# A change to a kernel

A Trainium2 kernel in raw Bass. Each change is traced through the code before it is run; then its result is given, and at the end why.

## The inputs

From the reference program:

~~~python
D_MODEL = 1024
BATCH = 1
SEQ = 512
DEPTH = 1
MOBA_HEADS = 8
MOBA_HEAD_DIM = 64
MOBA_BLOCK = 256
MOBA_TOPK = 3
MOBA_Q_CHUNK = 32
GLA_HEADS = 4
GLA_DK = D_MODEL // 2 // GLA_HEADS
GLA_DV = D_MODEL // GLA_HEADS
GLA_GATE_RANK = 16
GLA_GATE_TAU = 16.0
GLA_CHUNK = 64
T5_BUCKETS = 32
T5_MAX_DIST = 128
D_FF = 4 * D_MODEL
EPS = 1e-6
MOBA_WIDTH = MOBA_HEADS * MOBA_HEAD_DIM
GLA_K_WIDTH = GLA_HEADS * GLA_DK
GLA_V_WIDTH = GLA_HEADS * GLA_DV
IN_SPLIT_SIZES = (MOBA_WIDTH, MOBA_WIDTH, MOBA_WIDTH,
                  GLA_K_WIDTH, GLA_K_WIDTH, GLA_V_WIDTH, GLA_GATE_RANK, GLA_V_WIDTH,
                  D_MODEL, D_MODEL)
IN_SPLIT_POINTS = tuple(sum(IN_SPLIT_SIZES[:i + 1]) for i in range(len(IN_SPLIT_SIZES) - 1))
D_IN = sum(IN_SPLIT_SIZES)
DEPTH_2 = 2
FOX_HEADS = 8
FOX_HEAD_DIM = 64
FOX_WIDTH = FOX_HEADS * FOX_HEAD_DIM
RET_HEADS = 4
RET_HEAD_DIM = 128
RET_WIDTH = RET_HEADS * RET_HEAD_DIM
MIX_WIDTH = FOX_WIDTH + RET_WIDTH
D_FF_2 = 4 * D_MODEL
def setup_inputs(seed=0):
    out = dict(first_inputs(seed))
    for name, value in second_inputs(seed + 1).items():
        if name != "x":
            out[name + "_2"] = value
    return out
def setup_inputs(seed=0):
    import zlib
    import numpy as np
    out = dict(_drawn_inputs(seed))
    spreads = {}
    factors = {'moba_q_norm_g': 8.0,
     'moba_k_norm_g': 8.0,
     'gla_gate_bias': 3.581,
     'gla_out_norm_g': 3.25,
     'ret_gn_g_2': 8.0}
    for name, (base, spread) in spreads.items():
        noise = np.random.default_rng([zlib.crc32(name.encode()), seed]).standard_normal(out[name].shape)
        drawn = base * np.exp(spread * noise) if base else spread * noise
        out[name] = jnp.asarray(drawn.astype(out[name].dtype))
    for name, factor in factors.items():
        out[name] = (out[name] * factor).astype(out[name].dtype)
    return out
~~~

## The kernel

This version passes the check below. Parts that the changes do not touch are left out, as marked.

~~~python
from contextlib import ExitStack
import numpy as np
import concourse.bass as bass
from concourse import mybir
F32 = mybir.dt.float32
F32R = mybir.dt.float32r
BF16 = mybir.dt.bfloat16
U32 = mybir.dt.uint32
ALU = mybir.AluOpType
ACT = mybir.ActivationFunctionType
AX = mybir.AxisListType
KB = 1024
S = 512
# ... lines 14 to 38 left out
def flat(ws):
    out = []
    for w in ws:
# ... lines 42 to 45 left out
        else:
            out.append(w)
# ... lines 48 to 51 left out
class Queue:
    def __init__(self, sem):
        self.sem, self.ops, self.seen = sem, [], {}
    def op(self, fn, *waits, sem=None, inc=1, signal=True):
        need = {}
        for s, v in flat(waits):
            if v > self.seen.get(s, 0):
                need[s] = max(need.get(s, 0), v)
        self.seen.update(need)
        s = (sem or self.sem) if signal else None
        if s:
            s.n += inc
        self.ops.append((list(need.items()), fn, s, inc))
        return (s, s.n) if s else None
# ... lines 66 to 72 left out
def build(nc, xT, w_in, gate_up, w_bm, w_bg, w_out, w_up, w_down, w_in2, w_out2, w_ff1, w_ff2,
          consts, params, out, vrev, cneg):
    ctx = ExitStack()
    with ctx:
# ... lines 77 to 81 left out
        PE, V, A, G, SP = (Queue(sem(n)) for n in ("s_pe", "s_dve", "s_act", "s_pool", "s_sp"))
# ... lines 83 to 103 left out
        H = at("H", g0 + 12, [128, 8, S])
        ident, blk = cst[:, 0:128], cst[:, 128:256]
# ... lines 106 to 108 left out
        banks = [ctx.enter_context(nc.psum_tensor(f"ps{i}", [128, 512], F32)) for i in range(8)]
        free = [None] * 8
# ... lines 111 to 113 left out
        def slab(src, k0, k1, c0, c1, kind):
            v = src.rearrange("(k p) c -> p k c", p=128)[:, k0:k1, c0:c1]
# ... lines 116 to 120 left out
            slabs.append([(v, nk, ncol, 0)])
            for j, c in enumerate(cuts):
                pieces.append((n, 0, c, j == len(cuts) - 1))
        def pair_cols(src, j):
            v = src.rearrange("(k p) c -> p k c", p=128)
            n = len(slabs)
            slabs.append([(v[:, :, c:c + 128], 8, 128, o) for o, c in ((0, 128 * j), (1024, 512 + 128 * j))])
            pieces.append((n, 0, (0, 8, 0, 128), False))
            pieces.append((n, 1, (0, 8, 0, 128), True))
        def cols(src, c0, c1, k0=0, k1=8):
            for c in range(c0, c1, 256):
                slab(src, k0, k1, c, min(c + 256, c1), "T")
        def values(src, c0, c1):
            for c in range(c0, c1, 512):
                for k in (0, 4):
                    slab(src, k, k + 4, c, c + 512, "V")
# ... lines 137 to 183 left out
        def prepare(low=V):
# ... lines 185 to 190 left out
            src = stage[n % 2][:, o:o + nk * ncol].rearrange("p (k c) -> p k c", k=nk)[:, k0:k1, c0:c1]
            size = (k1 - k0) * (c1 - c0)
            m = c1 - c0
            if m <= 16:
                both = wh[i % 4][:, 0:8 * (32 + m)].rearrange("p (k c) -> p k c", k=8)
                hi, lo = both[:, :, 0:m], both[:, :, 32:32 + m]
            else:
                hi, lo = (w[i % 4][:, 0:size].rearrange("p (k c) -> p k c", k=k1 - k0) for w in (wh, wl))
            t_hi = A.op(lambda e: e.activation(hi, src, ACT.Copy), st_landed[n], w_free[i % 4], sem=s_whi)
            t_lo = low.op(lambda e: e.tensor_tensor(lo, src, hi.bitcast(F32), ALU.subtract),
                          st_landed[n], t_hi, w_free[i % 4], sem=s_wlo if low is V else None)
            if m <= 16:
                t_lo = [t_lo, V.op(lambda e: e.memset(both[:, :, m:32].bitcast(F32), 0.0), w_free[i % 4], sem=s_wlo)]
            w_tok[i] = (both if m <= 16 else hi, lo, t_hi, t_lo)
# ... lines 205 to 207 left out
        def piece(ahead=3):
            i = state["use"]
            state["use"] += 1
            while state["prep"] < min(i + ahead, len(pieces)):
                prepare()
            return i, w_tok[i]
        class Act:
            def __init__(self, hi, lo):
                self.hi, self.lo, self.t, self.free = hi, lo, [None] * 8, None
        P, Q = Act(Phi, Plo), Act(Qhi, Qlo)
        def product(o, w, k, c, x, kx, first, last, *waits, tok=slice(0, S), t_x=None):
            hi, lo, t_hi, t_lo = w
            PE.op(lambda e: e.matmul(o, hi[:, k, c], x.hi[:, kx, tok], start=first, stop=False),
                  t_hi, t_x or x.t[kx], list(waits), signal=False)
            PE.op(lambda e: e.matmul(o, hi[:, k, c], x.lo[:, kx, tok], start=False, stop=False), signal=False)
            return PE.op(lambda e: e.matmul(o, lo[:, k, c], x.hi[:, kx, tok], start=False, stop=last),
# ... lines 224 to 240 left out
        def gemm_thin(x, dst, wait):
# ... lines 242 to 244 left out
            for k in range(8):
                for v in (x.hi, x.lo):
                    last = k == 7 and v is x.lo
                    t = PE.op(lambda e, k=k, v=v, last=last: e.matmul(
                        banks[b][0:n, :], w[:, k, :], v[:, k, :], start=(k == 0 and v is x.hi), stop=last),
# ... lines 250 to 269 left out
        def gemm_tok(x, evac):
            for q in range(4):
                i, (hi, lo, t_hi, t_lo) = piece()
                for b in range(4):
                    for k in range(2):
# ... lines 275 to 277 left out
                        PE.op(lambda e, k=k, kk=kk, sl=sl, o=o, hi=hi: e.matmul(o, x.hi[:, kk, sl], hi[:, k, :],
                                                                                start=(kk == 0), stop=False),
                              t_hi, x.t[kk], free[b] if kk == 0 else None, signal=False)
                        PE.op(lambda e, k=k, kk=kk, sl=sl, o=o, hi=hi: e.matmul(o, x.lo[:, kk, sl], hi[:, k, :],
                                                                                start=False, stop=False), signal=False)
                        t = PE.op(lambda e, k=k, kk=kk, sl=sl, o=o, lo=lo: e.matmul(o, x.hi[:, kk, sl], lo[:, k, :],
# ... lines 284 to 292 left out
        def step_background():
            while background:
# ... lines 295 to 297 left out
                except StopIteration:
                    background.pop(0)
        pending = []
        def after_ticks(n, f):
            pending.append([n, f])
        def tick():
# ... lines 304 to 309 left out
            while pace[1] >= 1.0:
                pace[1] -= 1.0
                step_background()
        def later(*what):
            for f in what:
                for _ in range(3):
                    yield
                f()
        def spaced(what, n):
            for f in what:
                for _ in range(n):
                    yield
                f()
        def finish_background():
            while background:
                step_background()
        def split(x, k, src, t_src, sc=None, after=None):
            hi, lo = x.hi[:, k, :], x.lo[:, k, :]
            if sc is None:
                t1 = A.op(lambda e: e.activation(hi, src, ACT.Copy), t_src, x.free, after)
                t2 = V.op(lambda e: e.tensor_tensor(lo, src, hi.bitcast(F32), ALU.subtract), t1, t_src, x.free, after)
            else:
                t1 = A.op(lambda e: e.activation(hi, src, ACT.Copy, scale=sc), t_src, x.free, after)
                t2 = V.op(lambda e: e.scalar_tensor_tensor(out=lo, in0=src, scalar=sc, in1=hi.bitcast(F32),
                                                           op0=ALU.mult, op1=ALU.subtract), t1, t_src, x.free, after)
            x.t[k] = [t1, t2]
            return [t1, t2]
# ... lines 337 to 362 left out
        sq = [at("sq0", g0 + 80, [128, S]), at("sq1", g0 + 82, [128, S])]
        sq_free, rb_free = [None, None], [None]
        t_acc = None
        for k in range(8):
            split(P, k, H[:, k, :], [t_x[k // 2], t_prm], prm[:, V_G1 + k:V_G1 + k + 1])
            t_s = A.op(lambda e, k=k: e.activation(sq[k % 2][:, :], H[:, k, :], ACT.Square), t_x[k // 2], sq_free[k % 2])
            if k == 0:
                t_acc = V.op(lambda e: e.tensor_copy(accq[:, :], sq[0][:, :]), t_s, done(PE))
            else:
                t_acc = V.op(lambda e, k=k: e.tensor_tensor(accq[:, :], accq[:, :], sq[k % 2][:, :], ALU.add),
                             t_s, t_acc)
            sq_free[k % 2] = t_acc
# ... lines 375 to 378 left out
        t_const = [c9, t_prm, t_cst]
        def rms_scale(t_acc, rb_use=None):
            t_m = PE.op(lambda e: e.matmul(banks[4][:, :], onec[:, :], accq[:, :], start=True, stop=True),
                        t_acc, free[4], t_const)
            t = A.op(lambda e: e.activation(tB[:, :], banks[4][:, :], ACT.Ln, bias=epsc), t_m, rb_free[0], t_const)
# ... lines 384 to 388 left out
        def first_scale():
            rms_scale(t_acc)
            for i in range(4):
                t_m = PE.op(lambda e, i=i: e.matmul(banks[5][:, i:i + 1], accq[:, 128 * i:128 * i + 128],
                                                    onec[:, 0:1], start=True, stop=True), t_acc)
            t = A.op(lambda e: e.activation(rcol[:, 4:8], banks[5][:, 0:4], ACT.Ln, bias=epsc), t_m)
            free[5] = t
            t_rtok.append(A.op(lambda e: e.activation(rtok, rcol[:, 4:8], ACT.Exp, scale=-0.5), t))
        Eb = [at(f"E{i}", g0 + 10 + 2 * i, [128, S]) for i in range(2)]
        val = [at(f"val{i}", g0 + 14 + 2 * i, [128, S]) for i in range(2)]
        def pair_ring(name, off):
            return [[at(f"{name}{what}{i}", off + 2 * n + 6 * i, [128, S], F32R)
                     for n, what in enumerate(("qs", "kh", "kl"))] for i in range(2)]
        ring = [pair_ring(f"m{p}", g0 + 18 + 12 * p) for p in range(2)]
        vv = at("vv", g0 + 42, [128, 4, 8, 128], F32R)
        pS = [at(f"pS{i}", g0 + 58 + 2 * i, [128, S]) for i in range(4)]
        PT = [at(f"PT{i}", g0 + 66 + 6.5 * i, [128, 13, 128], F32R) for i in range(2)]
        ym = at("ym", g0 + 84, [128, 4, S])
        gqk = at("gqk", 80, [128, 8, S])
        gv = at("gv", 96, [128, 4, 1024])
        nm, sm, ri = stat[:, 0:32], stat[:, 32:64], stat[:, 64:96]
        def t5_bias():
            rev = at("rev", g0 + 69, [128, 640])
            lhs = at("t5col", g0 + 72, [33, 128])
            t5 = bass.AP(tensor=prm[:, :].tensor, offset=V_T5, ap=[[V_END, 33], [1, 8], [0, 16]])
            t_l = V.op(lambda e: e.tensor_copy(lhs[:, :].rearrange("p (h c) -> p h c", h=8), t5), t_prm)
            t = []
            for b, c in ((6, 0), (7, 320)):
                t_m = PE.op(lambda e, b=b, c=c: e.matmul(banks[b][:, 0:320], lhs[:, :], oh[:, c:c + 320], start=True,
                                                         stop=True), t_l, t_oh, free[b])
                t.append(V.op(lambda e, b=b, c=c: e.tensor_copy(rev[:, c:c + 320], banks[b][:, 0:320]), t_m))
                free[b] = t[-1]
            many = bass.AP(tensor=rev[:, :].tensor, offset=0, ap=[[640, 128], [0, 8], [1, 640]])
            return G.op(lambda e: e.dma_start(vrev.rearrange("h (a b) c -> (h a) b c", b=8), many), t, sem=s_c[8], inc=16)
        s_E = [sem(f"s_E{i}") for i in range(2)]
        t_E, E_free = {}, {}
        def load_E(h, *waits):
            src = bass.AP(tensor=vrev.tensor, offset=vrev.offset + 127 + h * 128 * 640, ap=[[639, 128], [1, S]])
            t_E[h] = G.op(lambda e: e.dma_start(Eb[h % 2][:, :], src), list(waits), sem=s_E[h % 2], inc=16)
        def to_sb(dst, t_r):
            def f(o, t, dst=dst):
                return V.op(lambda e: e.tensor_tensor(dst, o, rB[0:o.shape[0], :], ALU.mult), t, t_r)
            return f
        def hp(h):
            return slice(64 * (h % 2), 64 * (h % 2) + 64)
        s_dup = [[sem(f"s_dup{p}{i}") for i in range(2)] for p in range(2)]
        class Heads:
            def __init__(self, ring):
                self.ring, self.t, self.last_score = ring, {}, {}
            def ready(self, h):
                return h > 7 or len(self.t.get(h, ())) == 2
            def tiles(self, h):
                return self.ring[h // 2 % 2][h % 2]
            def room(self, j):
                if j < 2:
                    return None
                while j - 2 not in self.last_score:
                    step_background()
                return self.last_score[j - 2]
            def queries(self, j, src, t, sc, *waits):
                wait = [self.room(j), list(waits)]
                ts = []
                for h in (2 * j, 2 * j + 1):
                    qs, r, other = self.tiles(h)[0], hp(h), hp(h + 1)
                    hi, x = qs[r, :], src[r, :]
                    t1 = A.op(lambda e, hi=hi, x=x: e.activation(hi, x, ACT.Copy, scale=sc), t, wait)
                    t2 = V.op(lambda e, hi=hi, x=x, qs=qs, other=other: e.scalar_tensor_tensor(
                        out=qs[other, :], in0=x, scalar=sc, in1=hi.bitcast(F32), op0=ALU.mult, op1=ALU.subtract), t1, t)
                    self.t.setdefault(h, []).append([t1, t2])
                    ts += [t1, t2]
                return ts
            def keys(self, j, src, t, *waits):
                wait = [self.room(j), list(waits)]
                ts = []
                for h in (2 * j, 2 * j + 1):
                    _, kh, kl = self.tiles(h)
                    r, other, s = hp(h), hp(h + 1), s_dup[j % 2][h % 2]
                    hi, lo, x = kh[r, :], kl[r, :], src[r, :]
                    t1 = A.op(lambda e, hi=hi, x=x: e.activation(hi, x, ACT.Copy), t, wait)
                    t2 = V.op(lambda e, hi=hi, lo=lo, x=x: e.tensor_tensor(lo, x, hi.bitcast(F32), ALU.subtract), t1, t)
                    G.op(lambda e, hi=hi, kh=kh, other=other: e.dma_start(kh[other, :], hi), t1, wait, sem=s, inc=16)
                    t3 = G.op(lambda e, lo=lo, kl=kl, other=other: e.dma_start(kl[other, :], lo), t2, wait, sem=s, inc=16)
                    self.t.setdefault(h, []).append([t1, t2, t3])
# ... lines 472 to 481 stand in the diff
            rb_free[0] = t
            gain = prm[:, V_MK:V_MK + 1] if m % 2 else mqs
            t = V.op(lambda e: e.scalar_tensor_tensor(out=v[:, :], in0=v[:, :], scalar=gain, in1=s[:, :],
                                                      op0=ALU.mult, op1=ALU.mult), t)
            sq_free[m % 2] = t
            if m % 2:
                val_free[1] = heads.keys(j, v, t, t_xread)
            else:
                val_free[0] = heads.queries(j, v, t, 1.0, t_xread)
        def softmax_heads(heads, vv, t_v, bias_of, finished):
            t_max, t_exp, t_ri, t_pt, t_norm, biases = {}, {}, {}, {}, {}, {}
            hi_T, lo_T = PT
            def bias_for(n):
                if n < 32:
                    biases[n] = bias_of(n // 4, n % 4)
            def scores(n):
                if n >= 32:
                    return
                h, i = n // 4, n % 4
                w, sb, p, c = 128 * (i + 1), 4 + n % 2, pS[n % len(pS)], n
                bias, t_b = biases[n]
                qs, kh, kl = heads.tiles(h)
                q = qs[:, 128 * i:128 * i + 128]
                PE.op(lambda e: e.matmul(banks[sb][:, 0:w], q, kh[:, 0:w], start=True, stop=False),
                      heads.t[h], free[sb], signal=False)
                t = PE.op(lambda e: e.matmul(banks[sb][:, 0:w], q, kl[:, 0:w], start=False, stop=True))
                if n % 8 == 7:
                    heads.last_score[n // 8] = t
                t = V.op(lambda e: e.tensor_tensor_reduce(p[:, 0:w], banks[sb][:, 0:w], bias, -1.0, 3.0e38,
                                                          ALU.add, ALU.min, nm[:, c:c + 1]), t, t_b, pS_free[n % len(pS)])
                free[sb] = bias_read[n % 2] = bias_done[n] = t
                t_max[n] = t
            def exponentials(n):
                if n >= 32:
                    return
                w, p, c = 128 * (n % 4 + 1), pS[n % len(pS)], n
                t_exp[n] = A.op(lambda e: e.activation(p[:, 0:w], p[:, 0:w], ACT.Exp, bias=nm[:, c:c + 1], scale=-1.0,
                                                       accum_out=sm[:, c:c + 1]), t_max[n])
            def reciprocals(n):
                if 0 <= n < 32:
                    t_ri[n] = V.op(lambda e: e.reciprocal(ri[:, n:n + 1], sm[:, n:n + 1]), t_exp[n])
            def normalise(n):
                if 0 <= n < 32:
                    w, p = 128 * (n % 4 + 1), pS[n % len(pS)]
                    t_norm[n] = A.op(lambda e: e.activation(p[:, 0:w], p[:, 0:w], ACT.Copy, scale=ri[:, n:n + 1]), t_ri[n])
            def turn(n):
                h, i = n // 4, n % 4
                w, p = 128 * (i + 1), pS[n % len(pS)]
                t = t_norm[n]
                for j in range(i + 1):
                    t2 = PE.op(lambda e, j=j: e.transpose(banks[6][:, 128 * j:128 * j + 128],
                                                          p[:, 128 * j:128 * j + 128], ident), t, free[6])
                pS_free[n % len(pS)] = t2
# ... lines 535 to 543 stand in the diff
                    for x in (hi_T, lo_T):
                        last = j == 3 and x is lo_T
# ... lines 546 to 553 stand in the diff
                while not heads.ready((n + 3) // 4):
# ... lines 555 to 571 stand in the diff
            t1 = A.op(lambda e: e.activation(hi, o8, ACT.Copy, scale=sc), t, list(waits))
            t2 = V.op(lambda e: e.scalar_tensor_tensor(out=lo, in0=o8, scalar=sc, in1=hi.bitcast(F32),
                                                       op0=ALU.mult, op1=ALU.subtract), t1, t)
            return [t1, t2]
        def both_halves(dst, o, t, *waits):
            t1 = A.op(lambda e: e.activation(dst, o[64:128, :], ACT.Copy), t, list(waits))
            return V.op(lambda e: e.tensor_tensor(dst, o[0:64, :], dst, ALU.add), t1, t)
        pS_free, PT_free = [None] * 4, [None]
        t_mv = [None] * 4
        bias_done = {}
        bias_read = [None, None]
        moba = Heads(ring)
        def ev_val(m):
# ... lines 585 to 591 stand in the diff
        t_vrev = t5_bias()
        PT_free[0] = [t_vrev, c8, t_maskf]
        load_E(0, t_vrev, t_xread, t_rB, t_rtok)
        load_E(1)
        def ev_mv(b, o, t):
            t_mv[b] = split_values(vv, b, o, t, rtok[:, b:b + 1], t_rtok)
            return t_mv[b]
        gemm_tok(P, ev_mv)
        ym_t = [None] * 4
        def moba_done(h, o, t):
            ym_t[h // 2] = both_halves(ym[hp(h), h // 2, :], o, t)
            return ym_t[h // 2]
        def moba_bias(h, i):
            if i == 1 and 1 <= h < 7:
                load_E(h + 1, bias_done[4 * h - 1])
            return Eb[h % 2][:, 128 * (3 - i):S], t_E[h]
        background.append(softmax_heads(moba, vv, t_mv, moba_bias, moba_done))
        glow = at("glow", g0 + 94, [16, 512])
        t_glow = []
        pace[0] = 0.42
        t_gqk = [None] * 8
        def ev_gqk(j):
            def ev(o, t):
                t_gqk[j] = to_sb(gqk[:, j, :], t_rB)(o, t)
                return t_gqk[j]
            return ev
        for ev in (ev_val(2), ev_val(3), ev_gqk(0), ev_gqk(1), ev_val(4), ev_val(5), ev_gqk(2), ev_gqk(3),
                   ev_gqk(4), ev_val(6), ev_val(7), ev_gqk(5), ev_gqk(6), ev_gqk(7)):
            gemm(P, 8, ev)
        t_gv = []
        for half in range(2):
            def ev_gv(b, o, t, half=half):
                t_gv.append(V.op(lambda e: e.tensor_scalar(gv[:, b, 512 * half:512 * half + 512], o, rtok[:, b:b + 1],
                                                           None, ALU.mult), t, t_rtok))
                return t_gv[-1]
            gemm_tok(P, ev_gv)
        finish_background()
        t = gemm_thin(P, glow[:, :], None)
        t_glow.append(V.op(lambda e: e.tensor_tensor(glow[:, :], glow[:, :], rB[0:16, :], ALU.mult), t, t_rB))
        t_moba = [ym_t, PT_free, pS_free, free[4:8]]
        go = at("go", g0 + 28, [128, 8, S])
        gm = at("gm", g0 + 44, [128, 8, S])
        on = at("on", g0 + 60, [128, 8, S])
        Sst = at("Sst", g0 + 12, [128, 8, 256])
        b16 = at("b16", g0 + 20, [128, S])
        tm1 = at("tm1", g0 + 22, [128, S])
        tm2 = at("tm2", g0 + 24, [128, S])
        rst = at("rst", g0 + 26, [128, S])
        kiv = at("kiv", g0 + 76, [128, S])
        kdT = at("kdT", g0 + 78, [128, 4, 128])
        AT = at("AT", g0 + 10, [128, 4, 128])
        tg0 = V.op(lambda e: e.memset(rst[:, :], 1.0), t_moba)
        tg0 = V.op(lambda e: e.memset(rst[:, 0:S:64], 0.0), tg0)
        tg1 = V.op(lambda e: e.memset(AT[:, :, :], 0.0), t_moba, t_rB, t_rtok)
        t_on = [None] * 4
        def log_sigmoid(z, bias, n, t, w_a, w_b, dst_a, dst_b):
            t1 = A.op(lambda e: e.activation(dst_a, z, ACT.Abs, bias=bias), t, w_a)
            t1 = A.op(lambda e: e.activation(dst_a, dst_a, ACT.Exp, scale=-1.0), t1)
            t1 = A.op(lambda e: e.activation(dst_a, dst_a, ACT.Ln, bias=1.0), t1)
            t2 = V.op(lambda e: e.tensor_scalar(dst_b, z, bias, 0.0, ALU.add, ALU.min), t, t1, w_b)
            t3 = V.op(lambda e: e.tensor_tensor(dst_a, dst_b, dst_a, ALU.subtract), t2)
            return t3, t2
        def gla():
            last = [tg0, tg1]
            for hd in range(4):
                qd, kt = gqk[:, hd, :], gqk[:, 4 + hd, :]
                t = PE.op(lambda e, hd=hd: e.matmul(banks[4][:, :], gup[:, 128 * hd:128 * hd + 128], glow[:, :],
                                                    start=True, stop=True), t_gup, t_glow, free[4])
                bias = prm[:, V_GB + hd:V_GB + hd + 1]
                t, t_z = log_sigmoid(banks[4][:, :], bias, 128, t, [last, t_moba], [last, t_moba],
                                     tm1[:, :], tm2[:, :])
                free[4] = t_z
                t_b = V.op(lambda e: e.tensor_tensor_scan(b16[:, :], rst[:, :], tm1[:, :], 0.0, ALU.mult, ALU.add),
                           t, tg0, last)
                t_e = A.op(lambda e: e.activation(tm2[:, :], b16[:, :], ACT.Exp, scale=1.0 / 16), t_b)
                t_n = A.op(lambda e: e.activation(kiv[:, :], b16[:, :], ACT.Exp, scale=-1.0 / 16), t_b, last)
                t_q = V.op(lambda e, qd=qd: e.scalar_tensor_tensor(out=qd, in0=qd, scalar=float(128 ** -0.5),
                                                                   in1=tm2[:, :], op0=ALU.mult, op1=ALU.mult),
                           t_e, t_gqk[hd])
                t_ki = V.op(lambda e, kt=kt: e.tensor_tensor(kiv[:, :], kiv[:, :], kt, ALU.mult), t_n, t_gqk[4 + hd])
                b3 = b16[:, :].rearrange("p (n c) -> p n c", c=64)
                bl = bass.AP(tensor=b16[:, :].tensor, offset=63, ap=[[S, 128], [64, 8], [0, 64]])
                t_d = V.op(lambda e: e.tensor_tensor(tm1[:, :].rearrange("p (n c) -> p n c", c=64), b3, bl,
                                                     ALU.subtract), t_b)
                t_d = A.op(lambda e: e.activation(tm1[:, :], tm1[:, :], ACT.Exp, scale=-1.0 / 16), t_d)
                t_d = V.op(lambda e, kt=kt: e.tensor_tensor(tm1[:, :], tm1[:, :], kt, ALU.mult), t_d)
                yield
                for _ in range(7):
                    yield
# ... lines 681 to 685 left out
                t_at = V.op(lambda e: e.copy_predicated(AT[:, :, :], gmb, banks[4][:, :].rearrange(
                    "p (i c) -> p i c", i=4)), t, last, t_const)
# ... lines 688 to 694 left out
                yield
                yield
                t_s, t_sq = None, []
                for n in range(7):
# ... lines 699 to 710 left out
                    if n % 2:
                        yield
                yield
                for vh in range(2):
                    b = 6 + vh
                    if vh:
                        yield
# ... lines 718 to 731 left out
                    tt = A.op(lambda e, o=o, vh=vh: e.activation(sq[vh][:, :], o, ACT.Square), t_o, sq_free[vh])
                    t_sq.append(tt)
                yield
                yield
                t = V.op(lambda e: e.tensor_tensor(sq[0][:, :], sq[0][:, :], sq[1][:, :], ALU.add), t_sq)
                sq_free[1] = t
                yield
                sq_free[0] = tp = PE.op(lambda e: e.matmul(banks[5][:, :], onev[:, :], sq[0][:, :], start=True,
                                                           stop=True), t, free[5], t_const)
# ... lines 741 to 744 left out
                for vh in range(2):
                    o = on[:, 2 * hd + vh, :]
                    t2 = V.op(lambda e, o=o, vh=vh: e.scalar_tensor_tensor(
                        out=o, in0=o, scalar=prm[:, V_GO + vh:V_GO + vh + 1], in1=tm1[:, :],
                        op0=ALU.mult, op1=ALU.mult), t)
                t_on[hd] = t2
                last = [last, t2, t_s, t_at]
                yield
        background.append(gla())
# ... lines 754 to 768 left out
        def gate_output(j):
            s = sq[j % 2]
            t = A.op(lambda e: e.activation(s[:, :], go[:, j, :], ACT.Sigmoid), t_go[j], sq_free[j % 2])
            t = V.op(lambda e: e.tensor_tensor(s[:, :], go[:, j, :], s[:, :], ALU.mult), t)
            t = V.op(lambda e: e.tensor_tensor(go[:, j, :], on[:, j, :], s[:, :], ALU.mult), t, t_on)
            sq_free[j % 2] = t
# ... lines 775 to 780 left out
        background.append(spaced([lambda j=j: gate_output(j) for j in range(8)], 3))
        background.append(spaced([lambda j=j: sigmoid_of(gm, j, t_gm) for j in range(8)], 3))
# ... lines 783 to 789 left out
        background.append(spaced([lambda j=j: sigmoid_of(gh, j, t_gg) for j in range(8)], 1))
        background.append(spaced([lambda j=j: split(P, j, go[:, j, :], t_go[j]) for j in range(8)], 2))
# ... lines 792 to 803 left out
        for j in range(8):
            def ev(o, t, j=j):
                t1 = V.op(lambda e: e.tensor_tensor(gh[:, j, :], o, gh[:, j, :], ALU.mult), t, t_gg[j])
                t2 = V.op(lambda e: e.tensor_tensor(gh[:, j, :], gh[:, j, :], gm[:, j, :], ALU.add), t1, t_gm[j])
                t_gg[j] = t2
# ... lines 809 to 813 left out
        for j in range(8):
# ... lines 815 to 819 left out
            s = sq[j % 2]
            t_s = A.op(lambda e, j=j, s=s: e.activation(s[:, :], H[:, j, :], ACT.Square), t_h[j], sq_free[j % 2])
            if j == 0:
                t_acc = V.op(lambda e: e.tensor_copy(accq[:, :], sq[0][:, :]), t_s, done(PE))
            else:
                t_acc = V.op(lambda e, s=s: e.tensor_tensor(accq[:, :], accq[:, :], s[:, :], ALU.add), t_s, t_acc)
            sq_free[j % 2] = t_acc
        rl = [at("rl0", g0 + 28, [128, S]), at("rl1", g0 + 30, [128, S])]
        fq2 = [at("f0", g0 + 32, [128, S]), at("f1", g0 + 34, [128, S])]
        def hidden(scale_tok=None):
            t_start = done(PE, V, A)
            rl_free, f_free = [t_start, t_start], [t_start, t_start]
            def up(j, o, t):
# ... lines 833 to 839 left out
                t = A.op(lambda e: e.activation(f[:, :], r[:, :], ACT.Square), t_r, f_free[j % 2])
# ... lines 841 to 844 left out
        def ff(up, first):
            for g in range(4):
                for j in range(2 if g == 0 else 0, 8):
                    gemm(P, 8, lambda o, t, j=j: up(j, o, t))
                for j in range(6 if g == 3 else 8):
# ... lines 850 to 858 left out
                    if g == 3:
                        yield j
# ... lines 861 to 877 left out
        class Norm:
# ... lines 879 to 882 left out
            def tile(self, j):
# ... lines 884 to 888 left out
                if j == 1:
                    background.append(spaced([self.centre], 3))
# ... lines 891 to 899 left out
            def deviate(self, k, sl):
                t = V.op(lambda e: e.tensor_tensor(d8[:, k, sl], H[:, k, sl], cB[:, sl], ALU.subtract),
                         t_h[k], self.t_c, self.start)
                self.d[k] = [self.d[k], t]
                if k == 0:
                    self.acc2 = A.op(lambda e: e.activation(acc2[:, sl], d8[:, k, sl], ACT.Square), t, self.start)
                    self.d[k] = self.acc2
                    return
                s = sq[k % 2]
                t = A.op(lambda e: e.activation(s[:, sl], d8[:, k, sl], ACT.Square), t, sq_free[k % 2])
                self.d[k] = t
                self.pending.append((k, sl, s, t))
                if len(self.pending) > 1:
                    self.add()
            def add(self):
                k, sl, s, t = self.pending.pop(0)
                self.acc2 = V.op(lambda e: e.tensor_tensor(acc2[:, sl], acc2[:, sl], s[:, sl], ALU.add), t, self.acc2)
                sq_free[k % 2] = self.acc2
# ... lines 918 to 921 left out
            def mean(self, sl):
# ... lines 923 to 926 left out
                t = V.op(lambda e: e.tensor_tensor(qB[:, sl], muB[:, sl], cB[:, sl], ALU.subtract), t_m, self.start)
                self.q = A.op(lambda e: e.activation(qB[:, sl], qB[:, sl], ACT.Square), t)
                for k in range(8):
                    q = V if k < 2 else G
                    self.d[k] = q.op(lambda e, k=k: e.tensor_tensor(d8[:, k, sl], H[:, k, sl], muB[:, sl],
                                                                    ALU.subtract), t_m, t_h[k], self.d[k])
            def scale(self, sl):
                t = PE.op(lambda e: e.matmul(banks[5][:, sl], onec[:, :], acc2[:, sl], start=True, stop=True),
                          self.acc2, free[5])
                t = V.op(lambda e: e.tensor_tensor(qB[:, sl], banks[5][:, sl], qB[:, sl], ALU.subtract), t, self.q)
# ... lines 937 to 943 left out
            def shifted(self, k, sl, vb, keep):
                th = A.op(lambda e: e.activation(H[:, k, sl], d8[:, k, sl], ACT.Identity,
                                                 bias=prm[:, vb + k:vb + k + 1]), self.d[k])
                if keep:
                    t2 = A.op(lambda e: e.activation(P.hi[:, k, sl], H[:, k, sl], ACT.Copy), th, P.free)
                    t3 = V.op(lambda e: e.tensor_tensor(P.lo[:, k, sl], H[:, k, sl], P.hi[:, k, sl].bitcast(F32),
                                                        ALU.subtract), t2)
                    return th, [t2, t3]
                return th, th
        def last_pair(norm, scale, vg, vb, nxt, out_half=None):
            two = [(piece(3 - p), (next_bank(), 6 + p)) for p in range(2)]
            def part(p, hf, ks):
# ... lines 956 to 962 left out
                if scale:
                    t1 = V.op(lambda e: e.scalar_tensor_tensor(out=H[:, j, sl], in0=H[:, j, sl], scalar=scale,
                                                               in1=banks[b][:, sl], op0=ALU.mult, op1=ALU.add),
                              t, t_h[j])
                else:
                    t1 = V.op(lambda e: e.tensor_tensor(H[:, j, sl], H[:, j, sl], banks[b][:, sl], ALU.add),
# ... lines 969 to 1033 left out
            sq_free[:] = [norm.acc2, norm.acc2]
# ... lines 1035 to 1062 left out
        for L in range(2):
# ... lines 1064 to 1081 left out
            def ev_fl(o, t, L=L):
                t3, t2 = log_sigmoid(o, prm[0:8, V_BF + L:V_BF + L + 1], 8, t, t_ph, t_ph, lsg, lsb)
                box.append(t3)
                return t2
# ... lines 1086 to 1095 left out
            def query_sums():
# ... lines 1097 to 1099 left out
                t_cq.append(V.op(lambda e: e.tensor_copy(stat[:, 96:128], banks[6][:, 0:32]), t1))
                free[6] = t_cq[0]
            pS_free[:], PT_free[:] = [t_park, t_park, t_ph, t_ph], [[t_cn, t_c, t_ph]]
# ... lines 1103 to 1105 left out
            def load_cb(h, L=L):
                src = cneg[L][h:h + 1, :]
                t_Cb[h] = G.op(lambda e: e.dma_start(Cb[h % 2][:, :], bass.AP(
                    tensor=src.tensor, offset=src.offset, ap=[[0, 128], [1, S]])),
# ... lines 1110 to 1129 left out
            def first_heads():
# ... lines 1131 to 1133 left out
                background.append(softmax_heads(fox, fvv, t_fv, fox_bias, fox_done))
            pace[0] = 0.3
            after_ticks(12, first_heads)
# ... lines 1137 to 1142 left out
            def ev_r(j):
                def ev(o, t):
                    sc = 1.0 if j < 4 else float(128 ** -0.5)
                    t1 = V.op(lambda e: e.scalar_tensor_tensor(out=rdst(j), in0=o, scalar=sc, in1=tab[:, 0, :],
                                                               op0=ALU.mult, op1=ALU.mult), t, t_tab, t_ph, Q.free)
                    t2 = V.op(lambda e: e.scalar_tensor_tensor(out=rb[0:64, :], in0=o[64:128, :], scalar=sc,
                                                               in1=tab[64:128, 1, :], op0=ALU.mult, op1=ALU.mult),
                              r_free[0])
                    t3 = V.op(lambda e: e.scalar_tensor_tensor(out=rb[64:128, :], in0=o[0:64, :], scalar=sc,
                                                               in1=tab[0:64, 1, :], op0=ALU.mult, op1=ALU.mult))
                    t_r[j] = V.op(lambda e: e.tensor_tensor(rdst(j), rdst(j), rb[:, :], ALU.add), t1, t2, t3)
                    r_free[0] = t_r[j]
                    return t3
# ... lines 1156 to 1169 left out
            t_fox = [Q.t[3], PT_free, pS_free, free[4:8], bias_read, yf_free]
# ... lines 1171 to 1175 left out
            def normed(h, t_o):
                t = A.op(lambda e: e.activation(wk[:, :], yr[:, h, :], ACT.Square), t_o, t_fox, t_y[h - 1] if h else None)
# ... lines 1178 to 1180 left out
                yield
# ... lines 1182 to 1185 left out
            def retention():
                it_free, norm = t_fox, iter(())
                for h in range(4):
                    t_it = []
                    for j in range(4):
# ... lines 1191 to 1198 left out
                        t_it.append(t)
                        if j % 2:
                            next(norm, None)
                            yield
                    next(norm, None)
                    yield
# ... lines 1205 to 1213 left out
                    yield
                for _ in norm:
                    yield
                    yield
            background.append(retention())
            pace[0] = 0.62
            t_rg, gated = [None] * 4, []
            def gate():
                for j in range(4):
                    if j not in gated and t_y[j] and t_rg[j]:
                        gated.append(j)
# ... lines 1225 to 1249 left out
            sq_free[:] = [done(PE, V), done(PE, V)]
# ... lines 1251 to 1261 left out
            for j in ff(up, alpha):
                if norm is None:
                    sq_free[:] = [done(PE, V), done(PE, V)]
# ... lines 1265 to 1294 left out
def kernel(**inputs):
# ... lines 1296 to 1327 left out
    vrev = nc.dram_tensor("vrev", (8, 128, 640), _mybir.dt.float32, kind="Internal").ap()
    cneg = nc.dram_tensor("cneg", (2, 8, 512), _mybir.dt.float32, kind="Internal").ap()
# ... lines 1330 to 1334 left out
~~~

## The check

Each version is built for the chip and then run in the instruction-level simulator with its race detector on. The run must end, and the outputs must be finite and agree with the reference within bounds. A version can fail by a data race, a semaphore race, a deadlock, NaN or inf, wrong values, a read of memory that it has not written, or a refusal by the build. The simulator fills memory that was never written with NaN and refuses most reads of bytes that still belong to an earlier tile.

## Change 1, to the kernel above

~~~diff
--- before.py
+++ after.py
@@ -472,10 +472,23 @@
                     ts += [t1, t2]
                 return ts
         val_free = [None, None]
-        def qk_norm(heads, m, t_in):
+        owed = []
+        def settle():
+            while owed:
+                owed.pop(0)()
+        def qk_square(heads, m, t_in):
+            v, s = val[m % 2], sq[m % 2]
+            t = A.op(lambda e: e.activation(s[:, :], v[:, :], ACT.Square), t_in, sq_free[m % 2])
+            after_ticks(7, lambda: qk_mean(heads, m, t))
+        def qk_mean(heads, m, t):
+            settle()
+            s = sq[m % 2]
+            t = PE.op(lambda e: e.matmul(banks[7][:, :], blk, s[:, :], start=True, stop=True), t, free[7], t_const)
+            sq_free[m % 2] = free[7] = t
+            owed.append(lambda: qk_scale(heads, m, t))
+            after_ticks(2, settle)
+        def qk_scale(heads, m, t):
             j, v, s = m // 2, val[m % 2], sq[m % 2]
-            t = A.op(lambda e: e.activation(s[:, :], v[:, :], ACT.Square), t_in, sq_free[m % 2])
-            t = PE.op(lambda e: e.matmul(banks[7][:, :], blk, s[:, :], start=True, stop=True), t, free[7], t_const)
             t = A.op(lambda e: e.activation(tB[:, :], banks[7][:, :], ACT.Ln, bias=epsc), t, rb_free[0])
             free[7] = t
             t = A.op(lambda e: e.activation(s[:, :], tB[:, :], ACT.Exp, scale=-0.5), t)
@@ -535,9 +548,11 @@
                 hi, lo = (x[:, i:4 * i + 1:3, :] for x in (hi_T, lo_T))
                 src = banks[6][:, 0:w].rearrange("p (j q) -> p j q", j=i + 1)
                 t = A.op(lambda e: e.activation(hi, src, ACT.Copy), t2, PT_free[0])
-                t2 = V.op(lambda e: e.tensor_tensor(lo, src, hi.bitcast(F32), ALU.subtract), t, t2)
-                free[6] = [t, t2]
-                t_pt.setdefault(h, []).append([t, t2])
+                def low():
+                    t3 = V.op(lambda e: e.tensor_tensor(lo, src, hi.bitcast(F32), ALU.subtract), t, t2)
+                    free[6] = [t, t3]
+                    t_pt.setdefault(h, []).append([t, t3])
+                owed.append(low)
             def weigh(h):
                 o = banks[7][:, :]
                 for j in range(4):
@@ -546,8 +561,10 @@
                         t = PE.op(lambda e, j=j, x=x, last=last: e.matmul(
                             o[:, 128 * j:S], vv[:, j, h, :], x[:, 4 * j:3 * j + 4, :].rearrange("p b c -> p (b c)"),
                             start=(j == 0 and x is hi_T), stop=last), t_pt[h], t_v, free[7], signal=last)
-                PT_free[0] = t
-                free[7] = finished(h, o, t)
+                PT_free[0] = free[7] = t
+                def end():
+                    free[7] = finished(h, o, t)
+                owed.append(end)
             bias_for(0)
             bias_for(1)
             for n in range(-3, 32):
@@ -555,17 +572,22 @@
                     yield
                 reciprocals(n + 2)
                 normalise(n + 1)
+                settle()
                 scores(n + 3)
                 bias_for(n + 5)
                 yield
+                settle()
                 if n >= 4 and n % 4 == 0:
                     weigh(n // 4 - 1)
                 exponentials(n + 3)
                 if n >= 0:
                     turn(n)
                 yield
+            settle()
             yield
             weigh(7)
+            yield
+            settle()
         def split_values(vv, b, o, t, sc, *waits):
             o8 = o.rearrange("p (h d) -> p h d", h=8)
             hi, lo = vv[:, b, :, 0:64], vv[:, b, :, 64:128]
@@ -585,7 +607,7 @@
             def ev(o, t):
                 t1 = V.op(lambda e: e.tensor_tensor(val[m % 2][:, :], o, rB[:, :], ALU.mult),
                           t, t_rB, t_xread, val_free[m % 2])
-                after_ticks(9, lambda: qk_norm(moba, m, t1))
+                after_ticks(2, lambda: qk_square(moba, m, t1))
                 return t1
             return ev
         gemm_pair(P, ev_val(0), ev_val(1), between=first_scale)
~~~

### Trace

1. The hunks, in order.
 - Hunk 1: `qk_norm` becomes `qk_square` (ACT into `sq[m % 2]`), `qk_mean` (PE into bank 7) and `qk_scale` (the rest, through `tB`), joined by a shared list `owed` and by `settle`.
 - Hunk 2: in `turn`, the V subtraction that reads bank 6 and writes `lo_T` becomes a deferred `low`, which also sets `free[6]` and `t_pt`.
 - Hunk 3: in `weigh`, `PT_free[0] = free[7] = t`, and `finished` (reader of bank 7) becomes a deferred `end`.
 - Hunk 4: `settle()` calls in the softmax loop and its tail, and one more `yield`.
 - Hunk 5: `after_ticks(9, qk_norm)` becomes `after_ticks(2, qk_square)`. No tile, semaphore or shape is new.

2. Do the closures keep the right tokens? In `turn`, `t2` is the last transpose and `t` the `hi` copy. The old line rebound `t2`, but the new one uses `t3`, so `low` waits on `t, t2` as before. `i`, `h`, `lo` and `src` belong to that call of `turn`. In `weigh`, `t` is last bound to the signalled final matmul, and nothing rebinds it before `end`. `qk_mean` binds `t` to its matmul and passes that to `qk_scale`. All bindings hold.

3. Bank 6 by hand. `turn(0)` transposes under `free[6]`, issues A `hi`, and queues `low`. The generator yields. Iteration n=1 runs `reciprocals(3)`, `normalise(2)`, then `settle()`, so `low` is issued and `free[6] = [t, t3]`. Only in the second half does `turn(1)` read `free[6]`. Middle trip n=16: the first `settle()` issues `low` of 15, so `t_pt[3]` has its four entries before `weigh(3)`. Last trip n=31: `turn(31)`, yield, `settle()`, yield, `weigh(7)`; `t_pt[7]` has four. Could another bank-6 user enter while `free[6]` is stale? The printed users are `t5_bias`, called before this generator is appended, and `gla`, appended after `finish_background()`. `query_sums` uses bank 6 in the second part; its call site is left out. No printed line puts it between a `turn` and its `low`.

4. Is `lo_T` protected against the previous head's readers? `low` does not wait on `PT_free` itself. It waits on `t`, the `hi` copy, which waited on `PT_free[0]`. At n=4, `weigh(0)` stores its last matmul there before `turn(4)` issues `hi`. The order PE read, A `hi`, V `low` is therefore carried by semaphores. The V read and A read of bank 6 are also serial through `t`, so the collision warning of the Trainium skill's PSUM page does not apply.

5. Bank 7 by hand. After `weigh(0)`, `free[7]` is only the PE token, while `finished` still has to read the bank. Can a PE write slip in? The printed writers in this phase are `weigh` and `qk_mean`. `qk_mean` starts with `settle()`, which runs `end` and replaces `free[7]` by the V token, and that add follows the A copy. Then its matmul reads `free[7]`. The next `weigh` comes four iterations later and has `settle()` just before it.
 The other way round: after `qk_mean`, `qk_scale` still has to read bank 7. In the loop `weigh(h)` is preceded in the same half step by `settle()`, so the Ln is issued and `free[7]` holds the ACT token. Closed in both directions.

6. m=0 and m=1 come from one `gemm_pair`, so both may fall due on one tick. `qk_mean(0)` queues scale 0; `qk_mean(1)` settles it first, so bank 7 is read before it is rewritten. A second `settle` on an empty list is harmless. `t5_bias` writes bank 7 right after `gemm_pair`; the means come 9 ticks after the evacuations. It sets `free[7] = t[-1]`, and the means wait on that.

7. `sq`, `val`, `tB`. `qk_mean` frees `sq[m % 2]` at the PE token although `qk_scale` writes it later. Would someone take it in between? The next user of that parity is `qk_square(m+2)`. With one tick per k, val(2) and val(4) are three gemms (24 ticks) apart, and scale follows at 2+7+2 = 11 ticks. The scale is then issued before the next square and before `val_free` is read. The Exp that writes `s` follows the Ln, which waits on the mean matmul; the Exp must wait on that Ln, as printed. `tB` is covered by `rb_free[0]`, read inside `qk_scale`.

8. Re-entry. `qk_scale` calls `heads.keys` or `heads.queries`, whose `room` runs `step_background()` while `last_score[j - 2]` is missing. If `settle()` in the generator popped such a scale, Python would refuse to resume a running generator. Is this met? The tick placement is left out. Estimate of 8 ticks per `gemm(P, 8, ...)` and 32 per `gemm_tok`: 14·8 + 2·32 = 176 ticks, times 0.42 = 74 steps, against roughly 67 yields. The estimate fits the pace constant.
 `last_score[0]` is set by `scores(7)` at n=4, the 8th iteration, step 15. Scale of m=4 comes near 5·8+11 = 51 ticks, step 21. `last_score[1]` needs `scores(15)` at n=12, step 31; scale of m=6 comes near 91 ticks, step 38. Stalls: n=5 at step 17 needs heads 2, ready near 27 ticks (step 11); n=13 at step 33 needs head 4, ready near 59 ticks (step 24). So `room` finds its entry and does not step. The margin is 6 or 7 steps.

9. When `settle` runs from a tick and `room` did step, the outer generator is not active, and the Ln with `free[7] = t` was issued before `room`. A `weigh` issued in the nested step would see the right `free[7]`. Not a fault.

10. `after_ticks` is now called inside functions that `tick` runs, so `pending` grows while due entries are handled. The loop that does this is left out; no verdict rests on it.

11. Deadlock? `op` can wait only on tokens already handed out, so every wait points to an earlier issued instruction. Deferred ops land later on V, A and G, yet their producers are all earlier. V `reciprocals(n+3)` now precedes `low` of n; it waits on `t_exp[n+3]`, issued before `turn(n)`. No cycle. Skipped waits through `seen` go by the final queue order, so moving ops cannot lose one.

12. Tail. After `weigh(7)` there is `yield` and `settle()`, and `finish_background()` drains the generator before `free[4:8]` and `t_moba` are formed; `ym_t[3]` is filled. `owed` is empty before the second part, whose own done-callbacks go through the same `end`. Its own `finish_background` place is left out.

13. Weighing: no fault follows from the printed lines. The riskiest access is the deferred read of bank 7 by `finished` with `free[7]` holding only the PE token; the `settle()` that opens `qk_mean` and the one before `weigh` close it. The remaining risk is the re-entry of step 8 and the unseen tick loop. The forecast is a pass.

Verdict before the run: it passes the check (chance of passing: 85 in 100).

### Result

The version passed the check. It also gave the right result on a Trainium2 chip.

## Why change 1 passed

A near version failed with a data race:

~~~text
PsumBankConflict: PSUM bank conflict (core 0): PE WRITE(ps7) and the earlier Activation READ(ps7) both use PSUM bank 7, partitions 0-31, and nothing orders them: the earlier instruction is Activation instruction #34 and engine PE is only synchronized with Activation instructions through #32.
Prior Instruction I-1332 : ACT Activation wait:S[s_pe]>=8 out=[dt.float32@tB_73_set:[[512, 128], [1, 512]]] in=[dt.float32@ps7_set:[[512, 128], [1, 512]], dt.float32@rcol_71_set+8:[[16, 128], [1, 1]], 1, 0] func=ActivationFunctionType.Ln  update:S[s_act]++1
[cut]
~~~

From that version to this one:

~~~diff
--- before.py
+++ after.py
@@ -486,5 +486,6 @@
             t = PE.op(lambda e: e.matmul(banks[7][:, :], blk, s[:, :], start=True, stop=True), t, free[7], t_const)
             sq_free[m % 2] = free[7] = t
-            after_ticks(2, lambda: qk_scale(heads, m, t))
+            owed.append(lambda: qk_scale(heads, m, t))
+            after_ticks(2, settle)
         def qk_scale(heads, m, t):
             j, v, s = m // 2, val[m % 2], sq[m % 2]
@@ -576,4 +577,5 @@
                 bias_for(n + 5)
                 yield
+                settle()
                 if n >= 4 and n % 4 == 0:
                     weigh(n // 4 - 1)
~~~

The easiest place to break is bank 7 after `qk_mean`. `sq_free[m % 2] = free[7] = t` stores only the PE token, while the Ln that reads the bank is issued later. A PE writer issued in that gap has no wait on the Ln.

This version queues the reader with `owed.append(lambda: qk_scale(heads, m, t))`. The next `qk_mean` opens with `settle()`, which issues the Ln, and `free[7] = t` in `qk_scale` then names the ACT token before the next matmul reads `free[7]`. The second printed hunk puts `settle()` before `weigh`, the other PE writer while the softmax runs.

The near version had `after_ticks(2, lambda: qk_scale(heads, m, t))`, which `settle()` could not reach. Its message names a PE write and the Ln into `tB`, both on bank 7, with PE synchronized only through ACT #32 while the Ln is #34. The Ln waits for `S[s_pe]>=8`, very early, so the writer is likely the `qk_mean` of the other tile of the first pair, not `weigh`. The message does not print the writer. `t5_bias` also writes bank 7 but calls no `settle()`, and the passing run reports no conflict there.

The rule comes from the message and the Trainium skill's PSUM page: two engines on one bank and quadrant need an order. For the Ln of m=0 and the `qk_mean` of m=1 the code supplies it only through `free[7]`.

The trace in hindsight. The forecast was right. Steps 5 and 6 decided it, naming both bank 7 writers and the `settle()` before each.

Step 7 is false in "three gemms (24 ticks) apart": from `ev_val(2)` to `ev_val(4)` is four gemms, 32 ticks at its own rate. The order it claims still holds.

Step 8 is false in "roughly 67 yields": 35 iterations give 70, plus two in the tail, 72 without stalls. Its step numbers 15, 21, 31 and 38 recount correctly.

Step 3 is incomplete in "The printed users are": `last_pair`, also printed, takes `6 + p`, but its printed uses belong to the later norm part. Steps 7 and 8 rest on a guessed tick rate, steps 6 and 10 on the left-out tick code, and steps 3 and 12 on left-out call sites. The pass settles, for the schedule built, the doubts about re-entry and about `pending` growing.

To carry over. When a PSUM reader is deferred and the bank's free token meanwhile names only the writer, check that every later PE writer of that bank first forces the deferred reader to be issued. A tick delay alone does not do this.
